# Scan preparation's tanh projections and scan_state's carried-state output product: bank pairing and 64-row matmul tiling

A Trainium2 kernel in Tile, reviewed for correctness before it was run.

## The reference

~~~python
import jax, jax.numpy as jnp
from jax import lax
import numpy as np
D_MODEL = 1024
BATCH = 1
SEQ = 512
DEPTH = 1
DEC_BATCH = 1
DEC_SEQ = 1024
PAST_LEN = 128
D_POOL = D_MODEL // 2
D_RWKV = D_MODEL - D_POOL
POOL_WINDOWS = (2, 4, 8, 16)
N_POOL_GROUPS = len(POOL_WINDOWS)
POOL_GROUP = D_POOL // N_POOL_GROUPS
HEAD_DIM = 64
N_HEADS = D_RWKV // HEAD_DIM
R_DECAY = 64
R_AAA = 64
R_GATE = 160
N_DIR = 2
D_FF = 2816
P_RWKV = 3 * D_RWKV + N_DIR * R_DECAY + N_DIR * R_AAA + R_GATE
P_IN = D_POOL + P_RWKV
N_MOD = 9
RMS_EPS = 1e-6
GN_EPS = 64e-5
L2_EPS = 1e-12
kernel_name = "hybrid_pool_rwkv7_macaron_encoder"
def rmsnorm(x, g):
    x32 = x.astype(jnp.float32)
    y = x32 * lax.rsqrt(jnp.mean(x32 * x32, axis=-1, keepdims=True) + RMS_EPS) * g.astype(jnp.float32)
    return y.astype(x.dtype)
def modulate(h, shift, scale):
    return h * (1 + scale) + shift
def swiglu(h, w1, w3, w2):
    return (jax.nn.silu(h @ w1) * (h @ w3)) @ w2
def token_shift(z, mu):
    prev = jnp.pad(z[:, :-1], ((0, 0), (1, 0), (0, 0)))
    nxt = jnp.pad(z[:, 1:], ((0, 0), (0, 1), (0, 0)))
    return z + (0.5 * (prev + nxt) - z) * mu
def pool_mixer(z, pool_w, pool_scale):
    B, T, _ = z.shape
    z = z.astype(jnp.float32)
    cs = jnp.concatenate([jnp.zeros((B, 1, D_POOL), jnp.float32), jnp.cumsum(z, axis=1)], axis=1)
    t = jnp.arange(T)
    outs = []
    for gi, win in enumerate(POOL_WINDOWS):
        sl = slice(gi * POOL_GROUP, (gi + 1) * POOL_GROUP)
        lo = jnp.clip(t - win // 2, 0, T)
        hi = jnp.clip(t + win // 2, 0, T)
        csg = cs[..., sl]
        wsum = jnp.take(csg, hi, axis=1) - jnp.take(csg, lo, axis=1)
        count = (hi - lo).astype(jnp.float32)[None, :, None]
        outs.append(wsum / count - z[..., sl])
    p = jnp.stack(outs, axis=2)
    p = jnp.einsum('btgc,gcd->btgd', p, pool_w.astype(jnp.float32))
    return p.reshape(B, T, D_POOL) * pool_scale.astype(jnp.float32)
def wkv_scan(r, decay, k, v, kk, a, reverse):
    B, T, H, N = r.shape
    xs = tuple(jnp.moveaxis(t_, 1, 0) for t_ in (r, decay, k, v, -kk, kk * a))
    def step(S, inp):
        r_t, w_t, k_t, v_t, na_t, b_t = inp
        sa = jnp.einsum('bhvk,bhk->bhv', S, na_t)
        S = S * w_t[:, :, None, :] + sa[..., None] * b_t[:, :, None, :] + v_t[..., None] * k_t[:, :, None, :]
        y = jnp.einsum('bhvk,bhk->bhv', S, r_t)
        return S, y
    S0 = jnp.zeros((B, H, N, N), jnp.float32)
    _, y = lax.scan(step, S0, xs, reverse=reverse)
    return jnp.moveaxis(y, 0, 1)
def rwkv7_mixer(z, w0, w2, a0, a2, g2, k_k, k_a, r_k, lnx_g, lnx_b):
    B, T, _ = z.shape
    f32 = jnp.float32
    z = z.astype(f32)
    hd = lambda t_: t_.reshape(t_.shape[:-1] + (N_HEADS, HEAD_DIM))
    r = hd(z[..., 0:D_RWKV])
    k = hd(z[..., D_RWKV:2 * D_RWKV])
    v = hd(z[..., 2 * D_RWKV:3 * D_RWKV])
    o = 3 * D_RWKV
    zw = (z[..., o:o + R_DECAY], z[..., o + R_DECAY:o + 2 * R_DECAY])
    o += 2 * R_DECAY
    za = (z[..., o:o + R_AAA], z[..., o + R_AAA:o + 2 * R_AAA])
    o += 2 * R_AAA
    zg = z[..., o:o + R_GATE]
    kkh = hd(k_k.astype(f32))
    kah = hd(k_a.astype(f32))
    rkh = hd(r_k.astype(f32))
    kk = k * kkh
    kk = kk / jnp.maximum(jnp.sqrt(jnp.sum(kk * kk, axis=-1, keepdims=True)), L2_EPS)
    ys = []
    bonus = []
    for d in range(N_DIR):
        w_log = -jax.nn.softplus(-(w0[d].astype(f32) + jnp.tanh(zw[d]) @ w2[d].astype(f32))) - 0.5
        decay = hd(jnp.exp(-jnp.exp(w_log)))
        a = hd(jax.nn.sigmoid(a0[d].astype(f32) + za[d] @ a2[d].astype(f32)))
        k_d = k * (1 + (a - 1) * kah)
        ys.append(wkv_scan(r, decay, k_d, v, kk, a, reverse=(d == 1)))
        bonus.append(jnp.sum(r * k_d * rkh, axis=-1, keepdims=True) * v)
    y = ys[0] + ys[1]
    mean = jnp.mean(y, axis=-1, keepdims=True)
    var = jnp.mean(jnp.square(y - mean), axis=-1, keepdims=True)
    y = (y - mean) * lax.rsqrt(var + GN_EPS) * hd(lnx_g.astype(f32)) + hd(lnx_b.astype(f32))
    g = jax.nn.sigmoid(zg) @ g2.astype(f32)
    return (y + bonus[0] + bonus[1]).reshape(B, T, D_RWKV) * g
def encoder_layer(x, c, ada_w, ada_b, n1_pre, n1_post, f1_w1, f1_w3, f1_w2,
                  nm_pre, nm_post, w_in, shift_mu, pool_w, pool_scale,
                  w0, w2, a0, a2, g2, k_k, k_a, r_k, lnx_g, lnx_b, w_out,
                  n2_pre, n2_post, f2_w1, f2_w3, f2_w2):
    B = x.shape[0]
    mod = (jax.nn.silu(c) @ ada_w + ada_b).reshape(B, N_MOD, D_MODEL)[:, :, None, :]
    h = modulate(rmsnorm(x, n1_pre), mod[:, 0], mod[:, 1])
    x = x + 0.5 * mod[:, 2] * rmsnorm(swiglu(h, f1_w1, f1_w3, f1_w2), n1_post)
    h = modulate(rmsnorm(x, nm_pre), mod[:, 3], mod[:, 4])
    z = h @ w_in
    zp = z[..., :D_POOL]
    zr = token_shift(z[..., D_POOL:], shift_mu)
    m = jnp.concatenate([pool_mixer(zp, pool_w, pool_scale),
                         rwkv7_mixer(zr, w0, w2, a0, a2, g2, k_k, k_a, r_k, lnx_g, lnx_b)], axis=-1)
    m = m.astype(x.dtype) @ w_out
    x = x + mod[:, 5] * rmsnorm(m, nm_post)
    h = modulate(rmsnorm(x, n2_pre), mod[:, 6], mod[:, 7])
    x = x + 0.5 * mod[:, 8] * rmsnorm(swiglu(h, f2_w1, f2_w3, f2_w2), n2_post)
    return x
def encoder_trunk(x, c, params):
    for i in range(DEPTH):
        x = encoder_layer(x, c, *[p[i] for p in params])
    return x
def setup_inputs(seed: int = 0) -> dict:
    key = jax.random.key(seed)
    ks = iter(jax.random.split(key, 48))
    f32 = jnp.float32
    nrm = lambda shape, scale: scale * jax.random.normal(next(ks), shape, f32)
    L, D, F = DEPTH, D_MODEL, D_FF
    return {
        "x_prompt": nrm((BATCH, SEQ, D), 1.0),
        "x_sample": nrm((DEC_BATCH, DEC_SEQ, D), 1.0),
        "c_prompt": nrm((BATCH, D), 1.0),
        "c_sample": nrm((DEC_BATCH, D), 1.0),
        "ada_w": nrm((L, D, N_MOD * D), 0.5 * D ** -0.5),
        "ada_b": nrm((L, N_MOD * D), 0.01),
        "n1_pre": 1.0 + nrm((L, D), 0.05),
        "n1_post": 1.0 + nrm((L, D), 0.05),
        "f1_w1": nrm((L, D, F), D ** -0.5),
        "f1_w3": nrm((L, D, F), D ** -0.5),
        "f1_w2": nrm((L, F, D), F ** -0.5),
        "nm_pre": 1.0 + nrm((L, D), 0.05),
        "nm_post": 1.0 + nrm((L, D), 0.05),
        "w_in": nrm((L, D, P_IN), D ** -0.5),
        "shift_mu": jax.random.uniform(next(ks), (L, P_RWKV), f32),
        "pool_w": nrm((L, N_POOL_GROUPS, POOL_GROUP, POOL_GROUP), POOL_GROUP ** -0.5),
        "pool_scale": 1.0 + nrm((L, D_POOL), 0.1),
        "w0": -1.0 + nrm((L, N_DIR, D_RWKV), 0.5),
        "w2": nrm((L, N_DIR, R_DECAY, D_RWKV), R_DECAY ** -0.5),
        "a0": nrm((L, N_DIR, D_RWKV), 0.5),
        "a2": nrm((L, N_DIR, R_AAA, D_RWKV), 0.5 * R_AAA ** -0.5),
        "g2": nrm((L, R_GATE, D_RWKV), R_GATE ** -0.5),
        "k_k": 0.85 + nrm((L, D_RWKV), 0.05),
        "k_a": 1.0 + nrm((L, D_RWKV), 0.05),
        "r_k": nrm((L, D_RWKV), 0.5),
        "lnx_g": 1.0 + nrm((L, D_RWKV), 0.05),
        "lnx_b": nrm((L, D_RWKV), 0.01),
        "w_out": nrm((L, D, D), D ** -0.5),
        "n2_pre": 1.0 + nrm((L, D), 0.05),
        "n2_post": 1.0 + nrm((L, D), 0.05),
        "f2_w1": nrm((L, D, F), D ** -0.5),
        "f2_w3": nrm((L, D, F), D ** -0.5),
        "f2_w2": nrm((L, F, D), F ** -0.5),
    }
def reference(x_prompt, x_sample, c_prompt, c_sample, ada_w, ada_b, n1_pre, n1_post, f1_w1, f1_w3, f1_w2,
              nm_pre, nm_post, w_in, shift_mu, pool_w, pool_scale,
              w0, w2, a0, a2, g2, k_k, k_a, r_k, lnx_g, lnx_b, w_out,
              n2_pre, n2_post, f2_w1, f2_w3, f2_w2):
    params = (ada_w, ada_b, n1_pre, n1_post, f1_w1, f1_w3, f1_w2,
              nm_pre, nm_post, w_in, shift_mu, pool_w, pool_scale,
              w0, w2, a0, a2, g2, k_k, k_a, r_k, lnx_g, lnx_b, w_out,
              n2_pre, n2_post, f2_w1, f2_w3, f2_w2)
    y_prompt = encoder_trunk(x_prompt, c_prompt, params)
    y_sample = encoder_trunk(x_sample, c_sample, params)
    return (y_prompt, y_sample)
_drawn_inputs = setup_inputs
def setup_inputs(seed=0):
    import zlib
    import numpy as np
    out = dict(_drawn_inputs(seed))
    spreads = {}
    factors = {'ada_b': 4.013,
     'n1_pre': 4.813,
     'n1_post': 6.992,
     'nm_pre': 2.693,
     'nm_post': 3.946,
     'pool_scale': 13.205,
     'w2': 3.737,
     'k_k': 64.0,
     'k_a': 4.307,
     'lnx_g': 64.0,
     'lnx_b': 64.0,
     'n2_pre': 5.64,
     'n2_post': 7.981,
     'w0': 6.266}
    for name, (base, spread) in spreads.items():
        noise = np.random.default_rng([zlib.crc32(name.encode()), seed]).standard_normal(out[name].shape)
        drawn = base * np.exp(spread * noise) if base else spread * noise
        out[name] = __import__('jax').numpy.asarray(drawn.astype(out[name].dtype))
    for name, factor in factors.items():
        out[name] = (out[name] * factor).astype(out[name].dtype)
    return out
~~~

## The kernel before

This version passed the check below.

Parts that the change does not touch are left out, as marked.

~~~python
import math
from contextlib import ExitStack
import concourse.bass as bass
import concourse.tile as tile
from concourse import mybir
from concourse.masks import make_identity
from concourse._compat import with_exitstack
F32 = mybir.dt.float32
F32R = mybir.dt.float32r
I32 = mybir.dt.int32
AF = mybir.ActivationFunctionType
ALU = mybir.AluOpType
PSUM = bass.MemoryType.PSUM
DRAM = bass.MemoryType.DRAM
P = 128
D = 1024
KT = D // P
DFF = 2816
NF = DFF // P
TB = 512
L = 64
NC = TB // L
DECAY_C = math.exp(-0.5)
RMS_EPS = 1e-6
GN_EPS = 64e-5
L2_EPS = 1e-12
WINDOWS = (2, 4, 8, 16)
PAD = 8
AFTER_STATE = 200
AFTER_OTHER = 400
CHAIN_LEAD = 300
PRIO_INV, PRIO_PREP, PRIO_POST, PRIO_NORM, PRIO_ZFIN = -0.5, -0.5, 0.8, 0, 0.9
POOL_LATE = 4000
OUT_AT = 7
PIPE_LEAD = -300
GO, WAIT, CHAIN, PIPE = -1.0, -2.0, -3.0, -4.0
class Estimate:
    EXP = "Exp"
    def __init__(self):
        self.free = dict.fromkeys("VSGTY", 0.0)
        self.seen, self.rings, self.whole = {}, {}, set()
        self.last, self.table, self.moved = 0.0, None, 0.0
    def ring(self, t, key, bufs, whole=False):
        r = self.rings.setdefault(key, [])
        name = t.tensor.name
# ... lines 46 to 58 left out
    def box(self, ap):
# ... lines 60 to 62 left out
        a = ap.ap
        ps = abs(a[0][0]) if len(a) > 1 else 1 << 40
        p0, f0 = divmod(ap.offset, ps)
        f1 = f0
        for st, n in list(a)[1:]:
# ... lines 68 to 150 left out
def encoder_kernel(ctx, tc, x_prompt, x_sample, c_prompt, c_sample, ada_w, ada_b, n1_pre, n1_post,
# ... lines 152 to 156 left out
    V, S, G, T, SY = (Queue(est, *q) for q in (("V", nc.vector), ("S", nc.scalar), ("G", nc.gpsimd), ("T", nc.tensor),
# ... lines 158 to 163 left out
    cp = ctx.enter_context(tc.tile_pool(name="const", bufs=1))
    mp = ctx.enter_context(tc.tile_pool(name="main", bufs=1))
    pm = ctx.enter_context(tc.tile_pool(name="pmain", bufs=1, space=PSUM))
    ps = ctx.enter_context(tc.tile_pool(name="pside", bufs=1, space=PSUM))
    dp = ctx.enter_context(tc.tile_pool(name="scratch", bufs=1, space=DRAM))
    def ct(shape, dt=F32, name="c"):
        n = nm(name)
        return cp.tile(shape, dt, name=n, tag=n)
    def dt_(shape, name="d"):
        n = nm(name)
        return dp.tile(shape, F32, name=n, tag=n)
    def mt(shape, tag, bufs, dt=F32, pool=None):
        return est.ring((pool or mp).tile(shape, dt, name=nm(tag), tag=tag, bufs=bufs), (id(pool), tag), bufs)
    def pt(shape, tag, bufs, pool=None):
        return est.ring((pool or pm).tile(shape, F32, name=nm(tag), tag=tag, bufs=bufs), (id(pool), tag), bufs, True)
# ... lines 179 to 218 left out
    def until(f):
        while f() > est.free["T"] + 100:
            yield (f(),)
    def banks(n=1):
        yield from until(lambda: est.slot((id(ps), "sM"), 2, n))
    def pick():
        now = est.free["T"]
# ... lines 226 to 230 left out
    def has(*k):
        return lambda: all(x in flags for x in k)
    def mm(out, lhsT, rhs, start=True, stop=True):
        T.matmul(out, lhsT, rhs, start=start, stop=stop, skip_group_check=True)
    def tr(out, in_, ident_):
# ... lines 236 to 273 left out
    G.memset(edge, 1.0)
    for gi, w in enumerate(WINDOWS):
        for i in range(w // 2):
            G.memset(edge[:, gi, 0, i:i + 1], float(w) / float(w // 2 + i))
# ... lines 278 to 284 left out
    rows_in(rowsC, 8, c_sample[0], 8, S)
    pc_ = pt([P, TB], "y", 2)
    tr(pc_[:, 0:16], rowsC[0:16, :], ident[0:16, 0:16])
    S.activation(sc.rearrange("p k b -> p b k"), pc_[:, 0:16].rearrange("p (b k) -> p b k", b=2), AF.Silu)
# ... lines 289 to 301 left out
    def vector_loads():
# ... lines 303 to 308 left out
        todo += [(rowsA, 72 + 8 * i, v[0], 8) for i, v in
                 enumerate((n1_pre, n1_post, nm_pre, nm_post, n2_pre, n2_post))]
        todo += [(rowsB, 0, shift_mu[0, 0:15 * P], 15), None, (rowsB, 16, pool_scale[0], 4)]
        todo += [(rowsB, 20 + 8 * i, v[0].rearrange("d q -> (d q)"), 8) for i, v in enumerate((w0, a0))]
        todo += [(rowsB, 36 + 4 * i, v[0], 4) for i, v in enumerate((k_k, k_a, r_k, lnx_g, lnx_b))]
        for i, x in enumerate(todo):
            if x is None:
                SY.dma_start(rowsB[15:16, 0:32], shift_mu[0:1, 15 * P:15 * P + 32])
# ... lines 317 to 328 left out
    def vectors():
        rowsA, rowsB = vrows
        pv = pt([P, TB], "y", 2)
        tr(pv[:, 0:P], rowsB, ident)
        tr(pv[:, P:2 * P], rowsA, ident)
# ... lines 334 to 364 left out
    def ada_gen(pool, groups, lag, hook=None):
# ... lines 366 to 377 left out
        small = vector_loads() if hook else None
        for i, (g, kt) in enumerate(items):
            load(i + 2)
            if small:
                next(small, None)
            nch = 4 if g < 4 else 2
            if kt == 0:
                po = pt([P, TB], "s0", 1, pool=ps)
            t = tiles.pop(i)
            yield from until(lambda: est.ready(t))
            for j in range(nch):
                mm(po[32 * j:32 * j + 2, :], sc[:, kt, :], t[:, j * TB:(j + 1) * TB],
                   start=(kt == 0), stop=(kt == KT - 1))
            if hook and i == 6:
                hook()
            yield GO if not lag else float(lag)
            if kt == KT - 1:
# ... lines 395 to 402 left out
                yield WAIT
                pq = pt([P, TB], "s1", 1, pool=ps)
                for i4 in range(4):
                    tr(pq[:, i4 * P:(i4 + 1) * P], mr[:, i4 * P:(i4 + 1) * P], ident)
                msl = slice(16 * g, 16 * g + 4 * nch)
                V.tensor_tensor(modp[0][:, msl, :].rearrange("p (j i) b -> p j i b", i=4),
                                pq.rearrange("p (i j q) -> p j i q", i=4, j=4)[:, 0:nch, :, 0:2],
# ... lines 410 to 414 left out
    class WStream:
# ... lines 416 to 425 left out
        def split(self, upto):
            while self.ns <= min(upto, len(self.items) - 1):
# ... lines 428 to 434 left out
                E = G if g_ < now + POOL_LATE or g_ < v_ else V
# ... lines 436 to 447 left out
    def ffn_items(w1, w3, w2):
# ... lines 449 to 452 left out
        for c in range(NF // 2 - 1):
            u = up(2 * c) + up(2 * c + 1)
            if c:
                dn = down(c - 1)
                for e, at in enumerate((5, 7, 9, 11) if c == 1 else (2, 4, 7, 10)):
                    u.insert(at, dn[e])
            it += u
# ... lines 460 to 465 left out
    NAHEAD = 5
# ... lines 467 to 503 left out
    class Sumsq:
# ... lines 505 to 519 left out
        def finish(self):
            self.flush()
            pr = pt([P, TB], "y", 2)
            for j in range(4):
                mm(pr[:, j:j + 1], self.acc[:, j * P:(j + 1) * P], ones_col)
            ms = mt([P, 16], "ms", 2)
            V.tensor_scalar(ms[:, 0:4], pr[:, 0:4], 1.0 / D, RMS_EPS, op0=ALU.mult, op1=ALU.add)
            self.r = rsqrt(ms[:, 0:4], 4, "rstat", 6)
    def bcast(r):
        pb = pt([P, TB], "y", 2)
        for j in range(4):
            tr(pb[:, j * P:(j + 1) * P], r[:, j:j + 1].to_broadcast([P, P]), ident)
# ... lines 532 to 534 left out
    NB = 3
    GROUP = (1, 1, 0)
    xs = [dt_([KT, P, TB], "xs") for _ in range(NB)]
    XIN = (x_sample[0, 0:TB, :], x_sample[0, TB:2 * TB, :], x_prompt[0])
    YOUT = (y_sample[0, 0:TB, :], y_sample[0, TB:2 * TB, :], y_prompt[0])
# ... lines 540 to 591 left out
    def xin_gen(b, pool, keep=None):
# ... lines 593 to 598 left out
        for tt in range(4):
            xt = ld[tt]
            yield from until(lambda: est.ready(xt))
            tsl = slice(tt * P, (tt + 1) * P)
            for hf in range(2):
                yield from until(lambda: est.slot((id(ps), "sM"), 2))
                px = pt([P, TB], "sM", 2, pool=ps)
                for k4 in range(4):
                    kt = hf * 4 + k4
# ... lines 608 to 631 left out
    def mm3(out, w, h, sl, first, last):
        (wh, wl), (hh, hl) = w, h
        mm(out, wh[:, sl], hh, start=first, stop=False)
        yield GO
        mm(out, wh[:, sl], hl, start=False, stop=False)
        yield GO
        mm(out, wl[:, sl], hh, start=False, stop=last)
        yield GO
    def dense(tag, w, key, between=None, n=KT):
        for kt in range(n):
            if (key, kt) not in flags:
                yield has((key, kt))
            if kt % 4 == 0:
                w_ = ws.get() if w is None else w[kt // 4]
                if kt == 0:
                    yield from free(tag, 1, *w_)
                    out = pt([P, TB], tag, 1)
                else:
                    yield from free("y", 3, *w_)
            q = (kt % 4) * P
            yield from mm3(out, w_, hbuf[key][kt], slice(q, q + P), kt == 0, kt == n - 1)
            if between:
                yield from between(kt)
        return out
    def take_y(pool):
        yield from take(("y", pool))
        pl, tag = pool if isinstance(pool, tuple) else (pool, "y")
        return mt([P, KT, TB], tag, 1, pool=pl)
    def post_gen(b, stage, y, sq, ci, ypool, last=False):
        g = GROUP[b]
        yield from take("norm")
# ... lines 663 to 670 left out
        for kt in range(KT):
# ... lines 672 to 679 left out
            else:
                yield WAIT
                px = pt([P, TB], "y", 2)
                for tt in range(4):
                    tr(px[:, tt * P:(tt + 1) * P], y[:, kt, tt * P:(tt + 1) * P], ident)
# ... lines 685 to 701 left out
    def resid_gen():
# ... lines 703 to 705 left out
        for kt in range(KT):
            px = pt([P, TB], "s1", 1, pool=ps)
            tr(px[:, 0:P], coef[:, 8, kt, 0:1].to_broadcast([P, P]), ident)
            yield WAIT
            S.activation(outT[2][:, kt * P:(kt + 1) * P], px[:, 0:P], AF.Copy)
        xget = xget_of(xs[2])
        for kt in range(KT):
            x = xget(kt)
            yield from there(x)
            px = pt([P, TB], "s0", 1, pool=ps)
            for tt in range(4):
                tr(px[:, tt * P:(tt + 1) * P], x[:, tt * P:(tt + 1) * P], ident)
# ... lines 718 to 720 left out
    def out_gen(d, y, when):
        yield (when,)
        px = pt([P, TB], "u" if d % 2 == 0 else "v", 1)
        for tt in range(4):
            tr(px[:, tt * P:(tt + 1) * P], y[:, d, tt * P:(tt + 1) * P], ident)
# ... lines 726 to 748 left out
    def ffn_gen(b, which, key, on_h_free=None, ypool=None, insert=None):
# ... lines 750 to 766 left out
        def ycol(c, d):
# ... lines 768 to 772 left out
            yield from free("y", 2, *wd, *gt[2 * c], *gt[2 * c + 1])
            py = pt([P, TB], "y", 2)
            for i in range(2):
                q = 2 * P * i + P * (d % 2)
                yield from mm3(py, wd, gt[2 * c + i], slice(q, q + P), i == 0, i == 1)
            if c == 0:
                S.activation(y[:, d, :], py, AF.Copy)
# ... lines 780 to 801 left out
        NCH = NF // 2
# ... lines 803 to 818 left out
    GT = (TB, 2 * TB)
# ... lines 820 to 828 left out
    def z_finish(g, blocks, kind, j, zt, zw_, so_, gt):
        TT = GT[g]
        NTT = TT // P
        Z = zs[g]
        mid = zt[:, PAD:PAD + TT] if kind != "gw" else None
        if kind == "p":
# ... lines 835 to 849 left out
            yield WAIT
            for i, b in enumerate(blocks):
                pz = pt([P, TB], "y", 2)
                mm(pz, gt["w"][:, 2, j * P:(j + 1) * P], zt[:, PAD + i * TB:PAD + (i + 1) * TB])
                o = so_()
                S.activation(o, pz, AF.Copy, scale=pscale[:, j:j + 1])
# ... lines 856 to 858 left out
        if kind == "gw":
            for jj in range(4):
                for i, b in enumerate(blocks):
                    pg = pt([P, TB], "y", 2)
                    sl = slice(jj * P, (jj + 1) * P)
                    ts = slice(i * TB, (i + 1) * TB)
                    mm(pg, gt["w"][:, 0, sl], gt["g"][:, ts], stop=False)
                    mm(pg, gt["w"][96:128, 1, sl], gt["g2"][96:128, ts], start=False)
                    o = so_()
                    S.activation(o, pg, AF.Copy)
# ... lines 869 to 873 left out
        out = zo[:, 0:TT]
        pr = slice(96, 128) if kind == "g2" else slice(0, P)
        mcol1, mcolh = (g2mu1[96:128, 0:1], g2muh[96:128, 0:1]) if kind == "g2" else \
            (mu1[:, mi:mi + 1], muh[:, mi:mi + 1])
# ... lines 878 to 891 left out
        if kind == "v":
            vr = zw_("zsum")[:, 0:TT]
            S.activation(vr, rev(out), AF.Copy)
            for d, src in enumerate((out, vr)):
                for q in range(len(blocks)):
                    pz = pt([P, TB], "y", 2)
                    for tt in range(4):
                        tr(pz[:, tt * P:(tt + 1) * P], src[:, q * TB + tt * P:q * TB + (tt + 1) * P], ident)
# ... lines 900 to 905 left out
        if kind == "k":
# ... lines 907 to 910 left out
            yield WAIT
            pr_ = pt([P, TB], "y", 2)
            for tt in range(NTT):
                mm(pr_[:, 2 * tt:2 * tt + 2], sq[:, tt * P:(tt + 1) * P], bones2)
            ss = mt([P, 16], "ms", 2)
            V.tensor_scalar(ss[:, 0:2 * NTT], pr_[:, 0:2 * NTT], L2_EPS * L2_EPS, None, op0=ALU.max)
# ... lines 917 to 920 left out
            yield WAIT
            for i, b in enumerate(blocks):
                pb = pt([P, TB], "y", 2)
                for t4 in range(4):
                    tt = i * 4 + t4
# ... lines 926 to 944 left out
    def z_gen(g, order, blocks, keys, zp, on_h_free=None):
        TT = GT[g]
# ... lines 947 to 951 left out
        nraw = tags["zraw"][1]
        last = max(i for i, x in enumerate(order) if x[0] == "z" and 0 in x[2])
        zfree[0] = zp is not None
        for oi, x in enumerate(order):
            if x[0] != "z":
                gt["w"] = yield from take_y(None)
# ... lines 958 to 967 left out
            if x[1] not in raw:
                while live[0] >= nraw:
                    yield lambda: live[0] < nraw
                live[0] += 1
                zt = raw[x[1]] = zw_("zraw")
                G.memset(zt[:, 0:PAD], 0.0)
                G.memset(zt[:, PAD + TT:TT + 2 * PAD], 0.0)
            zt = raw[x[1]]
            for i in todo:
                yield has((keys[i], 0))
                pz = yield from dense("u" if (x[1] + i) % 2 == 0 else "v", w, keys[i])
                S.activation(zt[:, PAD + i * TB:PAD + (i + 1) * TB], pz, AF.Copy)
            if oi == last and on_h_free:
                on_h_free()
            if todo[-1] == len(blocks) - 1:
                zq.append((1, z_finish(g, blocks, kind, j, zt, zw_, so_, gt)))
        zq.append(None)
    class ScanBufs:
        def __init__(self, sp):
            self.sp = sp
            f = lambda shape, n: sp.tile(shape, F32, name=nm(n), tag=n, bufs=1)
            self.AR = f([P, 2, 2, 4, 2, L], "AR")
            self.BKt = f([P, 2, 2, 4, P], "BKt")
            self.MU = f([P, 3, 32, L], "MU")
            self.MA, self.MR = self.MU[:, 0], self.MU[:, 1]
            self.UV = self.MU[:, 2].rearrange("p (g d c h) f -> p g d c h f", g=2, d=2, c=4)
            self.XN = f([P, 61, 32], "XN")
            self.iw = self.XN[0:64, 53:61, :].rearrange("p t s -> p (t s)")
            self.SBD = f([P, 2, P], "SBD")
            self.Pt = f([P, 2, 4, L + 1], "Pt")
            self.PL = f([P, 2, 2, 2, 4], "PL")
            self.bank = [ps.tile([P, TB], F32, name=nm("sb"), tag=f"s{d}", bufs=1) for d in range(2)]
            G.memset(self.SBD, 0.0)
            G.memset(self.Pt, 1.0)
            self.yT, self.bq = {}, {}
    GL = 4 * L
    def st_(sb, shape, tag, bufs=1):
        return mt(shape, tag, bufs, pool=sb.sp)
    def cview(ap):
        a = [list(x) for x in ap.ap]
        s_, n_ = a[-1]
        return bass.AP(tensor=ap.tensor, offset=ap.offset, ap=a[:-1] + [[s_ * L, n_ // L], [s_, L]])
    pairs = [(g, p) for g in (1, 0) for p in range(4)]
    macros = [(i, hf) for i, (g, p) in enumerate(pairs) for hf in range(GT[g] // GL // 2)]
    def scan_prep(sb):
        AR, BKt, UV, MU, Pt, PL = sb.AR, sb.BKt, sb.UV, sb.MU, sb.Pt, sb.PL
        rd = (lambda ap: ap, rev)
        groups = [(m, gi) for m in range(len(macros)) for gi in range(2)]
        def load(n):
            if n >= len(groups):
                return None
            m, gi = groups[n]
            i, hf = macros[m]
            g, p = pairs[i]
            if ("zv", g, p) not in flags:
                return None
            Z, nblk = zs[g], GT[g] // GL
            ld = {}
            t = 2 * hf + gi
            toks = [slice(b * GL, (b + 1) * GL) for b in (t, nblk - 1 - t)]
            ld["wa"] = st_(sb, [P, 2, GL], "in_wa")
            for i, k_ in enumerate(("w", "a")):
                for d in range(2):
                    SY.dma_start(ld["wa"][64 * d:64 * d + 64, i, :], Z[k_][0][64 * d:64 * d + 64, toks[d]])
            for k_ in ("k", "kk", "r"):
                ld[k_] = st_(sb, [P, 2, GL], "in_" + k_)
                for d in range(2):
                    SY.dma_start(ld[k_][:, d, :], Z[k_][p][:, toks[d]])
            return ld
        ld = None
        flat = lambda x: x.rearrange("p d l -> p (d l)")
        for n, (m, gi) in enumerate(groups):
            i_, hf = macros[m]
            g, p = pairs[i_]
            nblk = GT[g] // GL
            nh = nblk // 2
            if ld is None:
                yield has(("zv", g, p))
                ld = load(n)
            yield from there(*ld.values())
            if hf == 0 and gi == 0:
                if i_ >= 2:
                    yield has(("post", i_ - 2))
                sb.bq[i_] = st_(sb, [P, GT[g]], "bq", 2)
            t = 2 * hf + gi
            blks = (t, nblk - 1 - t)
            fs = slice(p * P, (p + 1) * P)
            sg = st_(sb, [P, 2, GL], "sg")
            ta = st_(sb, [P, 2, GL], "ta")
            for i, (dst, wt, o) in enumerate(((sg, w2s, 0), (ta, a2s, 8))):
                for d in range(2):
                    rows = slice(64 * d, 64 * d + 64)
                    yield from banks()
                    pl = pt([P, TB], "sM", 2, pool=ps)
                    mm(pl[:, 0:GL], wt[rows, fs], ld["wa"][rows, i, :])
                    S.activation(dst[:, d, :], pl[:, 0:GL], AF.Tanh,
                                 bias=w0h[:, o + 4 * d + p:o + 4 * d + p + 1], scale=0.5)
                yield WAIT
            cs = st_(sb, [P, 2, GL], "cs")
            V.tensor_scalar(sg, sg, 0.5, 0.5, op0=ALU.mult, op1=ALU.add)
            for d in range(2):
                V.tensor_tensor_scan(rd[d](cs[:, d, :]), rst, rd[d](sg[:, d, :]), 0.0, ALU.mult, ALU.add)
            kd = ld["wa"]
            G.tensor_scalar(kd, ta, kah[:, p:p + 1], kam[:, p:p + 1], op0=ALU.mult, op1=ALU.add)
            yield WAIT
            pinv = sg
            S.activation(flat(pinv), flat(cs), AF.Exp, scale=DECAY_C)
            for d in range(2):
                S.activation(Pt[:, d, :, 1:], cview(rd[d](cs[:, d, :])), AF.Exp, scale=-DECAY_C)
            G.tensor_copy(PL[:, m % 2, gi], Pt[:, :, :, L])
            G.tensor_tensor(flat(kd), flat(kd), flat(ld["k"]), ALU.mult)
            V.scalar_tensor_tensor(flat(ta), flat(ta), 1.0, flat(ld["kk"]), ALU.add, ALU.mult)
            yield WAIT
            BK = st_(sb, [P, 4, 2, L], "cs")
            def bk(d):
                V.scalar_tensor_tensor(BK[:, :, 0, :], cview(rd[d](ta[:, d, :])), 0.5, cview(rd[d](pinv[:, d, :])),
                                       ALU.mult, ALU.mult)
                V.tensor_tensor(BK[:, :, 1, :], cview(rd[d](kd[:, d, :])), cview(rd[d](pinv[:, d, :])), ALU.mult)
            bk(0)
            for d in range(2):
                q = sb.bq[i_][:, blks[d] * GL:(blks[d] + 1) * GL]
                if t >= nh:
                    tq = ta[:, 0, :]
                    V.scalar_tensor_tensor(tq, kd[:, d, :], rkv[:, p:p + 1], ld["r"][:, d, :], ALU.mult, ALU.mult)
                    G.tensor_tensor(q, q, tq, ALU.add)
                else:
                    V.scalar_tensor_tensor(q, kd[:, d, :], rkv[:, p:p + 1], ld["r"][:, d, :], ALU.mult, ALU.mult)
            yield WAIT
            if m > 0:
                yield has(("st", m - 1, gi, 0), ("st", m - 1, gi, 1))
            for d in range(2):
                kk, r = rd[d](ld["kk"][:, d, :]), rd[d](ld["r"][:, d, :])
                V.scalar_tensor_tensor(AR[:, gi, d, :, 0, :], cview(kk), -1.0, Pt[:, d, :, 0:L], ALU.mult, ALU.mult)
                V.tensor_tensor(AR[:, gi, d, :, 1, :], cview(r), Pt[:, d, :, 1:], ALU.mult)
            for d in range(2):
                SY.dma_start(UV[64:128, gi, d].rearrange("l c h f -> l c (h f)"),
                             vtok[g][d][p][t * GL:(t + 1) * GL, :].rearrange("(c l) f -> l c f", l=L))
            for d in range(2):
                yield from banks()
                pk = pt([P, TB], "sM", 2, pool=ps)
                for c in range(4):
                    tr(pk[:, c * P:(c + 1) * P], BK[:, c, :, :].rearrange("p s l -> p (s l)"), ident)
                S.activation(BKt[:, gi, d].rearrange("p c f -> p (c f)"), pk, AF.Copy)
                yield WAIT
                yield from banks(2)
                pM = [pt([P, TB], "sM", 2, pool=ps) for h in range(2)]
                for c in range(4):
                    for h in range(2):
                        hs_ = slice(64 * h, 64 * h + 64)
                        mm(pM[h][:, c * P:(c + 1) * P], BK[hs_, c, :, :].rearrange("p s l -> p (s l)"),
                           AR[hs_, gi, d, c, :, :].rearrange("p s l -> p (s l)"))
                if d == 0:
                    bk(1)
                for h in range(2):
                    u0 = gi * 16 + d * 8 + h * 4
                    V.tensor_tensor(MU[:, 0:2, u0:u0 + 4, :].rearrange("p s c l -> p c s l"),
                                    pM[h].rearrange("p (c s l) -> p c s l", s=2, l=L),
                                    mask.unsqueeze(1).to_broadcast([P, 4, 2, L]), ALU.mult)
                if d == 0:
                    nld = load(n + 1)
                yield WAIT
            ld = nld
            flags.add(("ba", m, gi))
    def scan_inv(sb, gi):
        rows = slice(64 * gi, 64 * gi + 64)
        MA, N0, XS = sb.MA, sb.XN[rows, 0:32, :], sb.XN[rows, 32:48, :]
        tmp = sb.XN[rows, 48:53, :].rearrange("p t s -> p (t s)")
        two = lambda ap: ap.rearrange("p t (a s) -> p t a s", a=2)
        e_ = eyes[rows, 30:31]
        eye = bass.AP(tensor=e_.tensor, offset=e_.offset, ap=[list(e_.ap[0]), [-2, 16], [1, 32]])
        E = (V, G)[gi]
        for m in range(len(macros)):
            yield has(("ba", m, gi))
            yield from take("inv")
            U = slice(gi * 16, gi * 16 + 16)
            XG = sb.MU[0:64, 2, U, 0:32]
            diag = [MA[32 * q:32 * q + 32, U, 32 * q:32 * q + 32].rearrange("p u t -> p t u") for q in range(2)]
            S.activation(XS, eye, AF.Copy)
            for q in range(2):
                V.transpose(two(N0[32 * q:32 * q + 32]), diag[q].unsqueeze(2).to_broadcast([32, 32, 2, 16]))
            yield WAIT
            for j in range(31, 0, -1):
                lo = j // 2
                k_ = 16 - lo
                t3 = tmp[:, 0:k_ * j].rearrange("p (t s) -> p t s", s=j)
                E.tensor_tensor(t3, N0[:, j:j + 1, 0:j].to_broadcast([64, k_, j]),
                                XS[:, lo:16, j:j + 1].to_broadcast([64, k_, j]), ALU.mult)
                E.tensor_tensor(XS[:, lo:16, 0:j], XS[:, lo:16, 0:j], t3, ALU.add)
                if j % 3 == 1:
                    yield CHAIN
            for q in range(2):
                V.transpose(diag[q].rearrange("p (t a) u -> p t a u", a=2), two(XS[32 * q:32 * q + 32]))
            V.transpose(XG[0:32], MA[0:32, U, 0:32])
            yield WAIT
            yield from banks()
            pg = pt([P, TB], "sM", 2, pool=ps)
            for u in range(16):
                mm(pg[32:64, u * 32:u * 32 + 32], MA[0:32, gi * 16 + u, 32:64], XG[0:32, u, :])
            S.activation(XG[32:64], pg[32:64, :].rearrange("p (u i) -> p u i", i=32), AF.Copy)
            yield WAIT
            yield from banks()
            pe = pt([P, TB], "sM", 2, pool=ps)
            for u in range(16):
                mm(pe[0:32, u * 32:u * 32 + 32], XG[32:64, u, :], MA[32:64, gi * 16 + u, 32:64])
            S.activation(MA[0:32, U, 32:64], pe[0:32, :].rearrange("p (u i) -> p u i", i=32), AF.Copy)
            yield WAIT
            flags.add(("inv", m, gi))
            give("inv")
    def scan_state(sb, d):
        AR, BKt, UV, MA, MR, SBD, PL, bank = sb.AR, sb.BKt, sb.UV, sb.MA, sb.MR, sb.SBD, sb.PL, sb.bank[d]
        Wp = bank[0:64, 0:P]
        Up = bank[0:64, P:2 * P]
        for m, (i_, hf) in enumerate(macros):
            g, p = pairs[i_]
            nblk = GT[g] // GL
            nh = nblk // 2
            for c8 in range(8):
                gi, c = c8 // 4, c8 % 4
                if c == 0:
                    yield has(("inv", m, gi))
                zero = hf == 0 and c8 == 0
                lastc = hf == nh - 1 and c8 == 7
                us = [gi * 16 + d * 8 + h * 4 + c for h in range(2)]
                if not zero:
                    mm(Wp, AR[:, gi, d, c, 0, :], SBD[:, d, :], stop=False)
                for h in range(2):
                    mm(Wp[:, h * L:(h + 1) * L], MA[64:128, us[h], :], UV[64:128, gi, d, c, h, :], start=zero)
                wsb = sb.iw[:, d * P:(d + 1) * P]
                S.activation(wsb, Wp, AF.Copy)
                if not zero and not lastc:
                    s0p = st_(sb, [P, P], f"s0p{d}")
                    G.tensor_scalar(s0p, SBD[:, d, :], PL[:, m % 2, gi, d, c:c + 1], 0.0, op0=ALU.mult, op1=ALU.add)
                yield WAIT
                for h in range(2):
                    mm(Up[:, h * L:(h + 1) * L], MA[0:64, us[h], :], wsb[:, h * L:(h + 1) * L])
                S.activation(UV[0:64, gi, d, c].rearrange("p h f -> p (h f)"), Up, AF.Copy)
                yield WAIT
                if not lastc:
                    for h in range(2):
                        hs_ = slice(64 * h, 64 * h + 64)
                        mm(bank[hs_, 0:L], BKt[:, gi, d, c, hs_], UV[:, gi, d, c, h, :])
                yo = 256 + c * L
                if not zero:
                    mm(bank[:, yo:yo + L], SBD[:, d, :], AR[:, gi, d, c, 1, :], stop=False)
                for h in range(2):
                    mm(bank[64 * h:64 * h + 64, yo:yo + L], UV[:, gi, d, c, h, :], MR[:, us[h], :], start=zero)
                if not lastc:
                    for h in range(2):
                        hs_ = slice(64 * h, 64 * h + 64)
                        pl_ = PL[hs_, m % 2, gi, d, c:c + 1]
                        if zero:
                            V.tensor_scalar(SBD[hs_, d, hs_], bank[hs_, 0:L], pl_, None, op0=ALU.mult)
                        else:
                            V.scalar_tensor_tensor(SBD[hs_, d, hs_], bank[hs_, 0:L], pl_, s0p[hs_, hs_],
                                                   ALU.mult, ALU.add)
                if c == 3:
                    t = 2 * hf + gi
                    gb = t if d == 0 else nblk - 1 - t
                    if t == 0 and i_ not in sb.yT:
                        if i_ >= 1:
                            yield has(("post", i_ - 1))
                        if i_ not in sb.yT:
                            sb.yT[i_] = st_(sb, [P, GT[g]], "yT")
                    o = sb.yT[i_][:, gb * GL:(gb + 1) * GL]
                    if d == 1:
                        o = rev(o)
                    if t >= nh:
                        V.tensor_tensor(o, o, bank[:, 256:512], ALU.add)
                    else:
                        S.activation(o, bank[:, 256:512], AF.Copy)
                    flags.add(("st", m, gi, d))
                yield WAIT
    def scan_post(sb):
        for i_, (g, p) in enumerate(pairs):
            nblk = GT[g] // GL
            Z = zs[g]
            for t in range(nblk // 2, nblk):
                m = macros.index((i_, t // 2))
                yield has(("st", m, t % 2, 0), ("st", m, t % 2, 1))
                lo, hi = sorted((t, nblk - 1 - t))
                two = lambda ap: ap.rearrange("p (b l) -> p b l", l=GL)[:, lo:hi + 1:hi - lo, :]
                flat = lambda x: x.rearrange("p b l -> p (b l)")
                gt_ = st_(sb, [P, 2, GL], "pg")
                vt = st_(sb, [P, 2, GL], "pv")
                SY.dma_start(gt_, two(Z["g"][p]))
                SY.dma_start(vt, two(Z["v"][p]))
                y, bv = two(sb.yT[i_]), two(sb.bq[i_])
                yield from banks(2)
                pc = pt([P, 2, GL], "sM", 2, pool=ps)
                pb = pt([P, 2, GL], "sM", 2, pool=ps)
                for b in range(2):
                    mm(pc[:, b, :], center, y[:, b, :])
                for b in range(2):
                    mm(pb[:, b, :], bones, bv[:, b, :])
                S.activation(y, pc, AF.Copy)
                sq = st_(sb, [P, 2, GL], "psq")
                S.activation(sq, y, AF.Square)
                S.activation(bv, pb, AF.Copy)
                yield WAIT
                yield from banks()
                pr = pt([P, TB], "sM", 2, pool=ps)
                sqf = flat(sq)
                for tt in range(4):
                    mm(pr[:, 2 * tt:2 * tt + 2], sqf[:, tt * P:(tt + 1) * P], bones2)
                var = mt([P, 16], "ms", 2)
                V.tensor_scalar(var[:, 0:8], pr[:, 0:8], 1.0 / 64, GN_EPS, op0=ALU.mult, op1=ALU.add)
                r_ = rsqrt(var[:, 0:8], 8)
                V.tensor_copy(sqf.rearrange("p (t h f) -> p t h f", h=2, f=64),
                              r_.rearrange("p (t h) -> p t h", h=2).unsqueeze(3).to_broadcast([P, 4, 2, 64]))
                yield WAIT
                yield from there(vt, gt_)
                G.tensor_tensor(vt, vt, bv, ALU.mult)
                yield from banks()
                pr = pt([P, 2, GL], "sM", 2, pool=ps)
                for tt in range(4):
                    tr(flat(pr)[:, tt * P:(tt + 1) * P], sqf[:, tt * P:(tt + 1) * P], ident)
                V.tensor_tensor(y, y, pr, ALU.mult)
                V.tensor_scalar(y, y, lgv[:, p:p + 1], lbv[:, p:p + 1], op0=ALU.mult, op1=ALU.add)
                G.tensor_tensor(y, y, vt, ALU.add)
                G.tensor_tensor(y, y, gt_, ALU.mult)
                for i, gb in enumerate((lo, hi)):
                    b, o = (2, gb * GL) if g == 0 else (gb // 2, (gb % 2) * GL)
                    SY.dma_start(ms_[b][4 + p][:, o:o + GL], y[:, i, :])
                yield WAIT
            flags.add(("post", i_))
            if p == 3:
                flags.add(("m", g))
    def mload_gen(parts, pool=None):
        for key, b, k0, i, cond in parts:
            yield has(cond)
            yield from take("norm")
            h_half(key, i, pool)
            xget = xget_of(ms_[b], k0, k0 + 4)
            for kt in range(4):
# ... lines 1302 to 1365 left out
    with tc.tile_pool(name="early", bufs=1, reuse_waits="tile") as ep:
        with tc.tile_pool(name="ada", bufs=1, reuse_waits="tile") as ap:
# ... lines 1368 to 1390 left out
        with tc.tile_pool(name="zpool", bufs=1, reuse_waits="tile") as zp:
# ... lines 1392 to 1399 left out
    with tc.tile_pool(name="late", bufs=1, reuse_waits="tile") as lp:
# ... lines 1401 to 1408 left out
    with tc.tile_pool(name="tail", bufs=1, reuse_waits="tile") as tp:
# ... lines 1410 to 1412 left out
_INS = ['x_prompt', 'x_sample', 'c_prompt', 'c_sample', 'ada_w', 'ada_b', 'n1_pre', 'n1_post', 'f1_w1', 'f1_w3',
        'f1_w2', 'nm_pre', 'nm_post', 'w_in', 'shift_mu', 'pool_w', 'pool_scale', 'w0', 'w2', 'a0', 'a2', 'g2',
        'k_k', 'k_a', 'r_k', 'lnx_g', 'lnx_b', 'w_out', 'n2_pre', 'n2_post', 'f2_w1', 'f2_w3', 'f2_w2']
_OUTS = [((1, 512, 1024), 'float32'), ((1, 1024, 1024), 'float32')]
def kernel(**inputs):
# ... lines 1418 to 1421 left out
    from concourse.bass_utils import run_bass_kernel_spmd as _run
    nc = _bacc.Bacc("TRN2", target_bir_lowering=False, num_devices=1)
    arrays, args = {}, []
    for name in _INS:
        a = _np.ascontiguousarray(inputs[name])
        arrays[f"in_{name}_dram"] = a
        args.append(nc.dram_tensor(f"in_{name}_dram", a.shape, _mybir.dt.from_np(a.dtype), kind="ExternalInput").ap())
    for i, (shape, dtype) in enumerate(_OUTS):
        dt = _mybir.dt.from_np(_np.dtype(dtype))
        args.append(nc.dram_tensor(f"out_{i}_dram", shape, dt, kind="ExternalOutput").ap())
# ... lines 1432 to 1436 left out
~~~

## The change

The change tries to use the TensorE array better in the two scan generators. In `scan_prep` both directions' 64-row projections are issued back to back into two PSUM banks before the two Tanh activations, so their row tiles can overlap. In `scan_state` the product of the block-diagonal state with the receptance columns is split into its two 64x64 diagonal blocks, one per head. The zero blocks are then no longer multiplied, and the two heads use different corners of the array.

~~~diff
--- before.py
+++ after.py
@@ -1054,13 +1054,14 @@
             fs = slice(p * P, (p + 1) * P)
             sg = st_(sb, [P, 2, GL], "sg")
             ta = st_(sb, [P, 2, GL], "ta")
             for i, (dst, wt, o) in enumerate(((sg, w2s, 0), (ta, a2s, 8))):
-                for d in range(2):
+                yield from banks(2)
+                pls = [pt([P, TB], "sM", 2, pool=ps) for _ in range(2)]
+                for d, pl in enumerate(pls):
                     rows = slice(64 * d, 64 * d + 64)
-                    yield from banks()
-                    pl = pt([P, TB], "sM", 2, pool=ps)
                     mm(pl[:, 0:GL], wt[rows, fs], ld["wa"][rows, i, :])
+                for d, pl in enumerate(pls):
                     S.activation(dst[:, d, :], pl[:, 0:GL], AF.Tanh,
                                  bias=w0h[:, o + 4 * d + p:o + 4 * d + p + 1], scale=0.5)
                 yield WAIT
             cs = st_(sb, [P, 2, GL], "cs")
@@ -1207,9 +1208,11 @@
                         hs_ = slice(64 * h, 64 * h + 64)
                         mm(bank[hs_, 0:L], BKt[:, gi, d, c, hs_], UV[:, gi, d, c, h, :])
                 yo = 256 + c * L
                 if not zero:
-                    mm(bank[:, yo:yo + L], SBD[:, d, :], AR[:, gi, d, c, 1, :], stop=False)
+                    for h in range(2):
+                        hs_ = slice(64 * h, 64 * h + 64)
+                        mm(bank[hs_, yo:yo + L], SBD[hs_, d, hs_], AR[hs_, gi, d, c, 1, :], stop=False)
                 for h in range(2):
                     mm(bank[64 * h:64 * h + 64, yo:yo + L], UV[:, gi, d, c, h, :], MR[:, us[h], :], start=zero)
                 if not lastc:
                     for h in range(2):
~~~

## The check

The check is the build for the chip, then a run in the instruction-level simulator with its race detector on. The run must end, and the outputs must be finite and agree with the reference within bounds. The ways it can end:

A. it passes
B. a data race: two accesses to the same memory (SBUF, PSUM or DRAM) that nothing orders, a PSUM bank conflict among them
C. a semaphore race: a wait that different increments can meet, or an increment or clear that is not ordered with a wait and can change what the wait sees
D. deadlock or hang: instructions wait on each other for ever, whether the build finds the cycle, the simulator stops, or the run times out
E. NaN or inf turns up in an output or on the way
F. wrong values: finite, but they differ from the reference by more than the check allows
G. a read of memory that was never written or still holds another tile's data, or an access out of bounds
H. the build refuses the kernel: no space, an operand or instruction that the hardware rules do not allow, or a check of the builder such as low-precision accumulation
I. the chip stops the program with an error

## The review, before the run

**1. Written-bits in `bank` (riskiest).**
- The old code opened the y group with one 128-partition start. The new code opens two: `mm(bank[hs_, yo:yo+L], SBD[hs_, d, hs_], AR[hs_, gi, d, c, 1, :], stop=False)` for h=0, then h=1. The `UV`/`MR` matmuls with `start=zero` (False here) follow.
- The h=1 start is therefore issued while h=0's group is open in the same bank. If a start cleared all 128 partitions, h=0's second matmul would overwrite and y would be wrong.
- The Trainium skill's PSUM page says a start clears the whole bank only on the 32-partition quadrants it writes. Here h=0 owns quadrants 0 and 1, and h=1 owns 2 and 3.
- The passing kernel already relies on this in `ada_gen`. `mm(po[32 * j:32 * j + 2, :], ..., start=(kt == 0), stop=(kt == KT - 1))` keeps up to four groups open in one bank, one per quadrant, over the same columns.
- Data in the state columns 0:64 and in earlier y chunks loses its bits but not its bytes. Nothing accumulates onto it later: Wp, Up, state and each y chunk all open with their own start.

**2. Algebra of the split.**
- `SBD` is set by `G.memset(self.SBD, 0.0)` and afterwards written only at `SBD[hs_, d, hs_]`, so the off-diagonal blocks stay zero.
- Output rows `hs_` therefore need only K rows `hs_`. Shapes are lhsT [64,64], rhs [64,64], out [64,64].
- `us[h]` and `hs_` use the same head order. The zero trip skips both new matmuls, as before.

**3. Tile positions and collisions.**
- The two matmuls sit at (0,0) and (64,64), with operand and output start partitions that agree.
- A 64x64 fp32 tile is already used by `mm(Wp[:, h * L:(h + 1) * L], MA[64:128, us[h], :], ...)`, and an output starting at partition 64 by the state matmul.
- Different row tiles writing one bank collide only within a quadrant. These two write disjoint quadrants, and the neighbouring matmuls on that bank contract over all 128 rows.

**4. Ordering around `SBD` and `bank`.**
- VectorE rewrites `SBD[hs_, d, hs_]` after the y matmuls, so write-after-read now covers two narrower reads that Tile tracks.
- The next trip's `Wp` and y reads follow those writes.
- VectorE's read of `bank[hs_, 0:L]` stays ordered against PE writes in the same bank by Tile's bank tracking.
- All 128 rows of 256:512 are written before the c==3 read.

**5. `sM` slots in `scan_prep`.**
- Tag `sM` has two slots, and `pls` takes both after `yield from banks(2)`.
- The order is mm(0), mm(1), act(0), act(1), with no yield between.
- The other users during the scan (`pk`, `pM`, `pg`, `pe`, and `pc`/`pb`/`pr`) all issue their last read before yielding. No half-used tile of another generator can hold a slot that `pls[1]` needs.
- The `pM` pair already follows this two-tile pattern, including two `est.ring` calls before the first write.
- The second pass (`ta`) waits on the first pass's two activations, which come earlier in program order. No cycle forms.

**6. The two projections.**
- Rows 0:64 and 64:128 are different row tiles, but they write different banks, as `pM[h]` already does.
- Only `0:GL` (256 columns) is written and only that range is read.
- `rows` is set inside the matmul loop. The bias column `o + 4 * d + p` uses the second loop's own `d`. The outer `i` still selects `ld["wa"][rows, i, :]`.
- `kd = ld["wa"]` is overwritten later, after both passes.

**7. Remainder.**
- No tile, semaphore or DMA is added, so space is unchanged.
- Numerics stay fp32; only products with exact zeros disappear.
- Python-level flags (`ba`, `inv`, `st`, `post`) are unchanged. Fewer yields in `scan_prep` alter interleaving but not any data dependency.

The place deserving least trust is the pair of open y groups in `bank`, and `ada_gen` is a passing precedent for it.

A 93%, B 1.5%, C 0.3%, D 1.5%, E 0.4%, F 1.8%, G 0.5%, H 0.8%, I 0.2%

Forecast: A.

## The result

The version passed the check. It also gave the right result on a Trainium2 chip.

## An earlier try

An earlier version of this change failed with a data race:

~~~text
PsumBankConflict: PSUM bank conflict (core 0): PE WRITE(sb1973_9080) and the earlier PE WRITE(sb1973_9080) both use PSUM bank 4, partitions 0-31, and nothing orders them: the earlier instruction is PE instruction #5048 and engine PE is only synchronized with PE instructions through #5025. PSUM collision: two Tensor Engine matmuls from different row tiles (stationary operands at SBUF partitions 0 and 64, tiling mode 64x64) write the same PSUM bank quadrant (partitions 0-63 and 0-63) without ordering. The PE array runs different row tiles of one tiling mode concurrently; on trn2 this is NRT error 1004 (PSUM_COLLISION) at 4 or more fp32 columns per matmul and silently wrong sums at 1-2 columns. Order the two with a semaphore wait, or put them on different banks. (neuron-cc's scheduler fences such pairs, in a pass concourse does not run; Tile serializes the accesses to each PSUM bank.)
[cut]
~~~

From that version to this one:

~~~diff
--- before.py
+++ after.py
@@ -987,22 +987,23 @@
             self.sp = sp
             f = lambda shape, n: sp.tile(shape, F32, name=nm(n), tag=n, bufs=1)
             self.AR = f([P, 2, 2, 4, 2, L], "AR")
             self.BKt = f([P, 2, 2, 4, P], "BKt")
             self.MU = f([P, 3, 32, L], "MU")
             self.MA, self.MR = self.MU[:, 0], self.MU[:, 1]
             self.UV = self.MU[:, 2].rearrange("p (g d c h) f -> p g d c h f", g=2, d=2, c=4)
             self.XN = f([P, 61, 32], "XN")
             self.iw = self.XN[0:64, 53:61, :].rearrange("p t s -> p (t s)")
-            self.SBD = f([P, 2, L], "SBD")
+            self.SBD = f([P, 2, P], "SBD")
             self.Pt = f([P, 2, 4, L + 1], "Pt")
             self.PL = f([P, 2, 2, 2, 4], "PL")
             self.bank = [ps.tile([P, TB], F32, name=nm("sb"), tag=f"s{d}", bufs=1) for d in range(2)]
+            G.memset(self.SBD, 0.0)
             G.memset(self.Pt, 1.0)
             self.yT, self.bq = {}, {}
     GL = 4 * L
     def st_(sb, shape, tag, bufs=1):
         return mt(shape, tag, bufs, pool=sb.sp)
     def cview(ap):
         a = [list(x) for x in ap.ap]
         s_, n_ = a[-1]
         return bass.AP(tensor=ap.tensor, offset=ap.offset, ap=a[:-1] + [[s_ * L, n_ // L], [s_, L]])
@@ -1171,60 +1172,63 @@
                 mm(pe[0:32, u * 32:u * 32 + 32], XG[32:64, u, :], MA[32:64, gi * 16 + u, 32:64])
             S.activation(MA[0:32, U, 32:64], pe[0:32, :].rearrange("p (u i) -> p u i", i=32), AF.Copy)
             yield WAIT
             flags.add(("inv", m, gi))
             give("inv")
     def scan_state(sb, d):
         AR, BKt, UV, MA, MR, SBD, PL, bank = sb.AR, sb.BKt, sb.UV, sb.MA, sb.MR, sb.SBD, sb.PL, sb.bank[d]
         Wp = bank[0:64, 0:P]
         Up = bank[0:64, P:2 * P]
-        heads = [(h, slice(64 * h, 64 * h + 64)) for h in range(2)]
         for m, (i_, hf) in enumerate(macros):
             g, p = pairs[i_]
             nblk = GT[g] // GL
             nh = nblk // 2
             for c8 in range(8):
                 gi, c = c8 // 4, c8 % 4
                 if c == 0:
                     yield has(("inv", m, gi))
                 zero = hf == 0 and c8 == 0
                 lastc = hf == nh - 1 and c8 == 7
                 us = [gi * 16 + d * 8 + h * 4 + c for h in range(2)]
                 if not zero:
-                    for h, hs_ in heads:
-                        mm(Wp[:, h * L:(h + 1) * L], AR[hs_, gi, d, c, 0, :], SBD[hs_, d, :], start=h == 0, stop=False)
+                    mm(Wp, AR[:, gi, d, c, 0, :], SBD[:, d, :], stop=False)
                 for h in range(2):
                     mm(Wp[:, h * L:(h + 1) * L], MA[64:128, us[h], :], UV[64:128, gi, d, c, h, :], start=zero)
                 wsb = sb.iw[:, d * P:(d + 1) * P]
                 S.activation(wsb, Wp, AF.Copy)
                 if not zero and not lastc:
-                    s0p = st_(sb, [P, L], f"s0p{d}")
+                    s0p = st_(sb, [P, P], f"s0p{d}")
                     G.tensor_scalar(s0p, SBD[:, d, :], PL[:, m % 2, gi, d, c:c + 1], 0.0, op0=ALU.mult, op1=ALU.add)
                 yield WAIT
                 for h in range(2):
                     mm(Up[:, h * L:(h + 1) * L], MA[0:64, us[h], :], wsb[:, h * L:(h + 1) * L])
                 S.activation(UV[0:64, gi, d, c].rearrange("p h f -> p (h f)"), Up, AF.Copy)
                 yield WAIT
                 if not lastc:
-                    for h, hs_ in heads:
+                    for h in range(2):
+                        hs_ = slice(64 * h, 64 * h + 64)
                         mm(bank[hs_, 0:L], BKt[:, gi, d, c, hs_], UV[:, gi, d, c, h, :])
                 yo = 256 + c * L
                 if not zero:
-                    for h, hs_ in heads:
-                        mm(bank[hs_, yo:yo + L], SBD[hs_, d, :], AR[hs_, gi, d, c, 1, :], stop=False)
-                for h, hs_ in heads:
-                    mm(bank[hs_, yo:yo + L], UV[:, gi, d, c, h, :], MR[:, us[h], :], start=zero)
+                    for h in range(2):
+                        hs_ = slice(64 * h, 64 * h + 64)
+                        mm(bank[hs_, yo:yo + L], SBD[hs_, d, hs_], AR[hs_, gi, d, c, 1, :], stop=False)
+                for h in range(2):
+                    mm(bank[64 * h:64 * h + 64, yo:yo + L], UV[:, gi, d, c, h, :], MR[:, us[h], :], start=zero)
                 if not lastc:
-                    pl_ = PL[:, m % 2, gi, d, c:c + 1]
-                    if zero:
-                        V.tensor_scalar(SBD[:, d, :], bank[:, 0:L], pl_, None, op0=ALU.mult)
-                    else:
-                        V.scalar_tensor_tensor(SBD[:, d, :], bank[:, 0:L], pl_, s0p, ALU.mult, ALU.add)
+                    for h in range(2):
+                        hs_ = slice(64 * h, 64 * h + 64)
+                        pl_ = PL[hs_, m % 2, gi, d, c:c + 1]
+                        if zero:
+                            V.tensor_scalar(SBD[hs_, d, hs_], bank[hs_, 0:L], pl_, None, op0=ALU.mult)
+                        else:
+                            V.scalar_tensor_tensor(SBD[hs_, d, hs_], bank[hs_, 0:L], pl_, s0p[hs_, hs_],
+                                                   ALU.mult, ALU.add)
                 if c == 3:
                     t = 2 * hf + gi
                     gb = t if d == 0 else nblk - 1 - t
                     if t == 0 and i_ not in sb.yT:
                         if i_ >= 1:
                             yield has(("post", i_ - 1))
                         if i_ not in sb.yT:
                             sb.yT[i_] = st_(sb, [P, GT[g]], "yT")
                     o = sb.yT[i_][:, gb * GL:(gb + 1) * GL]
~~~

## Which parts matter

Each of these was run through the same check:

- the change without its part at lines 1058 to 1063 (from `for d in range(2):`) of the kernel before: passed the check
- the change without its part at lines 1211 to 1211 (from `mm(bank[:, yo:yo + L], SBD[:, d, :], AR[:, gi, d, c, 1, :], stop=False`) of the kernel before: passed the check

## Why

**The two y starts.** The new pair is `mm(bank[hs_, yo:yo + L], SBD[hs_, d, hs_], AR[hs_, gi, d, c, 1, :], stop=False)`. Head 0 reads rows 0-63 and writes partitions 0-63. Head 1 reads rows 64-127 and writes partitions 64-127. The row tiles differ and the bank is the same, but no quadrant is shared, so the race detector's rule lets the two overlap without a fence.

Written-bits hold for the same reason. The Trainium skill's PSUM page says a start clears the bank only on the quadrants it writes. Head 1's start therefore leaves head 0's bits set, and the later `MR` matmul adds.

**The earlier try decides which split is allowed.** It also split Wp: `AR[hs_, gi, d, c, 0, :]` against `SBD[hs_, d, :]`, both heads into `Wp = bank[0:64, 0:P]`. The tool reports "stationary operands at SBUF partitions 0 and 64, tiling mode 64x64" writing "partitions 0-63 and 0-63". By reading, only the Wp group fits: there, writers from rows 0 and rows 64 follow each other with nothing between.

Its `start=h == 0` took care of the written-bits but not of the collision. This version keeps `mm(Wp, AR[:, gi, d, c, 0, :], SBD[:, d, :], stop=False)`, one 128-row matmul. Copying the y loop onto Wp is the small slip that breaks it.

**Other 64-row writers on `bank`.** There are two, both on partitions 0-63.
- The Wp head matmuls use `MA[64:128, us[h], :]`, rows 64. The Up matmuls use `MA[0:64, us[h], :]`, rows 0. Up reads `wsb`, which ScalarE copies from Wp, so Up and the y pair after it follow Wp.
- Within one trip, Up and y head 0 share the row tile at 0. Up and y head 1 share no quadrant.
- The next trip's Wp heads (rows 64) follow this trip's y head 0 (rows 0). VectorE rewrites `SBD[hs_, d, hs_]` only after the y matmuls have read it, and the next `Wp` matmul reads the new `SBD`.
- When `lastc` is true there is no SBD update. But then c8 is 7 and c is 3, so `bank[:, 256:512]` is read after y, and Tile's bank tracking orders the next write to the bank after that read.

**Values.** `G.memset(self.SBD, 0.0)` and writes only to `SBD[hs_, d, hs_]` keep the off-diagonal blocks zero. The split drops only products with those zeros. If VectorE wrote a full row of `SBD`, y and Wp would disagree (not run).

**The projections.** `pls` holds two `sM` tiles. PSUM tiles are padded to a bank, so the row tiles at 0 and 64 write different banks. Each Tanh reads its own tile, and the `ta` pass reuses the slots after those reads. Both directions are 256 columns wide and would fit one 512-column bank. Packing them there would put two row tiles on the same quadrants, the collision above (not run).

**What the runs show.** With either part left out, the check passed, so neither part covers for the other.

**Not settled.** The message names no source line, so placing it in Wp is a reading. No run isolates the written-bits rule, though lost bits would have removed the carried state from head 0's y. No timing is shown, so whether the tiles really overlap is open.

## On a chip

The simulator pass alone would leave open whether the unfenced row tiles collide in real timing, but the version also gave the right result on a Trainium2 chip. That agrees with the Trainium skill's PSUM page, which reports error 1004 or wrong sums for two row tiles of one tiling mode that share a bank and a quadrant. The page reports no measurement of two row tiles in different quadrants of one bank, and it quotes a stricter AWS rule, that different row tiles cannot access one bank at the same time. Nothing shown tells how many chip runs were made or whether the change is faster.

## The review in hindsight

The forecast was right. The step that decided it is in point 3: "Different row tiles writing one bank collide only within a quadrant. These two write disjoint quadrants". This is exactly the line between the version that passed and the earlier try.

There is one gap in that same point: "the neighbouring matmuls on that bank contract over all 128 rows." That holds for the matmuls directly beside the y pair except on a `lastc` trip, but not for the whole bank. The Up matmuls use `MA[0:64, us[h], :]` and the Wp head matmuls use `MA[64:128, us[h], :]`, both 64 rows on partitions 0-63. On a `lastc` trip the state matmuls are skipped, so Up stands directly before the y pair. Up shares the row tile of y head 0 and no quadrant with y head 1. The other places are safe because of the `wsb` copy, the `SBD` rewrite and the read at c == 3, none of which the review used to rule out a row-tile collision.

It also ranked the written-bits first. The earlier try failed on the row-tile collision, which deserved that place.

## What to carry to other kernels

When a matmul is split by contraction rows, list for each piece its start row, its bank and its output quadrants. Pieces from different row tiles of one tiling mode that share a bank and any quadrant need to be ordered by a wait or an explicit drain, or moved to different banks or quadrants. Choosing `start` flags so that the written-bits survive does not remove a row-tile collision; check the two rules separately. Include the other 64-row matmuls on the same bank, across trips and on trips where a conditional matmul is skipped.
